# A change to a kernel

A Trainium2 kernel in Tile. Each change is traced through the code before it is run; then its result is given, and at the end why.

## The reference

~~~python
import numpy as np
def setup_inputs():
    batch, heads, seq, dim = (8, 12, 1024, 64)
    return {'Q': np.random.randn(batch, heads, seq, dim).astype(np.float32), 'K': np.random.randn(batch, heads, seq, dim).astype(np.float32), 'V': np.random.randn(batch, heads, seq, dim).astype(np.float32), 'stride': 64}
def reference(Q: np.ndarray, K: np.ndarray, V: np.ndarray, stride: int) -> np.ndarray:
    batch, heads, seq, dim = Q.shape
    scale = 1.0 / np.sqrt(dim)
    result = np.zeros_like(V)
    for i in range(seq):
        attend_positions = np.arange(0, seq, stride)
        q = Q[:, :, i:i + 1, :].copy()
        k = K[:, :, attend_positions, :].copy()
        v = V[:, :, attend_positions, :].copy()
        scores = np.einsum('bhqd,bhkd->bhqk', q, k) * scale
        weights = np.exp(scores - np.max(scores, axis=-1, keepdims=True))
        weights = weights / (np.sum(weights, axis=-1, keepdims=True) + 1e-10)
        result[:, :, i, :] = np.einsum('bhqk,bhkd->bhqd', weights, v)[:, :, 0, :]
    return result.astype(np.float32)
import numpy as _np_drawn
_drawn = setup_inputs
def setup_inputs():
    _np_drawn.random.seed(228257001)
    return _drawn()
~~~

## The kernel

This version passes the check below. Lines that stand in the diff are not repeated here, as marked.

~~~python
import dataclasses
import math
from contextlib import ExitStack
import concourse.bass as bass
import concourse.tile as tile
from concourse import bass_utils, mybir
from concourse._compat import with_exitstack
FP32 = mybir.dt.float32
BF16 = mybir.dt.bfloat16
I16 = mybir.dt.int16
I32 = mybir.dt.int32
AF = mybir.ActivationFunctionType
ALU = mybir.AluOpType
def _ap_with(ap: bass.AP, new_ap, extra_offset: int = 0) -> bass.AP:
    return dataclasses.replace(
        ap, ap=[list(p) for p in new_ap], offset=ap.offset + extra_offset
    )
def _copy(nc, out: bass.AP, in_: bass.AP):
    sides = [
        mybir.BassSymbolicTensorAccessPattern(
            ap=side.ap, dtype=side.dtype, bass_ap=side,
            is_dma=True, for_custom_bir_dma=True,
        )
        for side in (in_, out)
    ]
    return nc.sync.add_instruction(
        mybir.InstDMACopy(
            name=nc.get_next_instruction_name(), engine=mybir.EngineType.SP,
            ins=sides[:1], outs=sides[1:], queue="qSPDynamicHW",
            mode="Copy",
        )
# ... lines 32 to 41 stand in the diff
            deps.add(self.writer.get(k))
            own.add(self.writer.get(k))
        for k in writes:
            deps.update(self.readers.get(k, ()))
            deps.add(self.writer.get(k))
            own.add(self.writer.get(k))
        deps.discard(None)
        for k in reads:
# ... lines 50 to 58 stand in the diff
        known = {e: {} for e in self.ENGINES}
        before = {e: {} for e in self.ENGINES}
        signals = set()
        carriers = {}
        for i, o in enumerate(self.ops):
            if o["gate"]:
                carriers.setdefault(o["gate"], []).append(i)
        def learn(e, d):
# ... lines 67 to 87 stand in the diff
                    waits.append(d)
                learn(e, d)
            o["waits"], o["gates"] = waits, gate_waits
            signals.update(waits)
            done = dict(known[e])
            if o["lane"] == e:
                for k, v in before[e].items():
                    done[k] = max(done.get(k, -1), v)
                before[e] = done
            done[o["lane"]] = i
            o["done"] = done
# ... lines 99 to 114 stand in the diff
            "POOL": nc.gpsimd, "SP": nc.sync,
        }
# ... lines 117 to 141 stand in the diff
def kernel_body(
    ctx: ExitStack,
    tc: tile.TileContext,
    Q: bass.AP,
    K: bass.AP,
    V: bass.AP,
    stride: int,
    out: bass.AP,
):
    nc = tc.nc
    B, H, S, D = Q.shape
    NK = S // stride
    scale = 1.0 / math.sqrt(D)
    P = 128
    HG = 4
# ... lines 157 to 168 stand in the diff
    k_raw = sb.tile([P, NC, D], FP32, name="k_raw")
    v_raw = sb.tile([P, NC, D], FP32, name="v_raw")
    k_bf = sb.tile([P, NC, D], BF16, name="k_bf")
# ... lines 172 to 197 stand in the diff
            nc, qn[g % QBUFS],
            _ap_with(Q, [[HG * SD // n, n], [1, HG * SD // n]], g * HG * SD),
        ), writes=[f"qn{g % QBUFS}{h}" for h in range(2)], lane=f"q{g % QBUFS}")
    kv_src = [[stride * D, P], [2 * HG * SD, NC], [1, D]]
    def load_rows(name, tile_, src, lane):
        op("SP", lambda: nc.sync.dma_start(tile_, _ap_with(src, kv_src)),
           writes=[name], lane=lane)
    load_rows("k_raw", k_raw, K, f"out{OBUFS - 2}")
    load(0)
    load_rows("v_raw", v_raw, V, f"out{OBUFS - 1}")
    for g in range(1, QBUFS):
        load(g)
    op("POOL", lambda: nc.gpsimd.memset(identity, 0.0), writes=["identity"])
    op("POOL", lambda: nc.gpsimd.affine_select(
# ... lines 212 to 236 stand in the diff
    halves = (slice(0, 4), slice(4, NC))
    def key_rows(m):
        part = halves[m]
        op("ACT", lambda: nc.scalar.copy(k_bf[:, part], k_raw[:, part]),
           reads=["k_raw"], writes=[f"k_bf{m}"])
        op("DVE", lambda: nc.vector.transpose(
            k_r[:, part].rearrange("p n d -> p (n d)").bitcast(I32),
            k_bf[:, part].rearrange("p n d -> p (n d)").bitcast(I32),
# ... lines 245 to 251 stand in the diff
        )
        op(e, lambda: fn(
            k_t[dst : dst + 32, 2 * part.start + c : 2 * part.stop : 2, :, col : col + NK],
            k_r[src : src + 32, part].rearrange(
# ... lines 256 to 352 stand in the diff
    for s in range(4):
        keys(0, 0, s)
    for s in range(4):
        keys(1, 0, s)
    cast(0)
    transpose(0)
    for s in range(4):
        keys(0, 1, s)
    for s in range(4):
# ... lines 362 to 453 stand in the diff
        nc.clear_and_free_semaphores(sems)
    tc.no_sync_barrier()
    end = send(NG - 1, 1)
    tc.declare_no_dep(end.ins, landed, reason="waits for the older stores alone")
_INS = ['Q', 'K', 'V', 'stride']
_OUTS = [((8, 12, 1024, 64), 'float32')]
_NUMBERS = {'stride': 64}
def kernel(**inputs):
    import numpy as _np
    import concourse.bacc as _bacc
    import concourse.tile as _tile
    from concourse import mybir as _mybir
    from concourse.bass_utils import run_bass_kernel_spmd as _run
    nc = _bacc.Bacc("TRN2", target_bir_lowering=False, num_devices=1)
    arrays, args = {}, []
    for name in _INS:
        if name in _NUMBERS:
            args.append(_NUMBERS[name])
            continue
        a = _np.ascontiguousarray(inputs[name])
        if a.dtype.kind in "iu":
            a = a.astype(_np.int64)
        arrays[f"in_{name}_dram"] = a
        args.append(nc.dram_tensor(f"in_{name}_dram", a.shape, _mybir.dt.from_np(a.dtype), kind="ExternalInput").ap())
    for i, (shape, dtype) in enumerate(_OUTS):
        dt = _mybir.dt.from_np(_np.dtype(dtype))
        args.append(nc.dram_tensor(f"out_{i}_dram", shape, dt, kind="ExternalOutput").ap())
    with _tile.TileContext(nc) as tc:
        kernel_body(tc, *args)
    r = _run(nc, [arrays], core_ids=[0])
    got = tuple(r.results[0][f"out_{i}_dram"] for i in range(len(_OUTS)))
    return got[0]
~~~

## The check

Each version is built for the chip and then run in the instruction-level simulator with its race detector on. The run must end, and the outputs must be finite and agree with the reference within bounds. A version can fail by a data race, a semaphore race, a deadlock, NaN or inf, wrong values, a read of memory that it has not written, or a refusal by the build. The simulator fills memory that was never written with NaN and refuses most reads of bytes that still belong to an earlier tile. Tile gives a tile its slot at its first write; tiles of one tag take their slots in the order in which the code first writes them, while other ready work may be reordered; a deadlock over slots is found when the kernel is built.

## Change 1, to the kernel above

~~~diff
--- before.py
+++ after.py
@@ -32,10 +32,13 @@
     )
 class Program:
     ENGINES = ("PE", "DVE", "ACT", "POOL", "SP")
-    def __init__(self, nc, tc):
+    LOOPS = ("PE", "DVE")
+    def __init__(self, nc, tc, period, turns):
         self.nc, self.tc, self.ops = nc, tc, []
+        self.period, self.turns = period, turns
         self.writer, self.readers = {}, {}
-    def op(self, engine, fn, reads=(), writes=(), after=(), lane=None, gate=None, gates=(), looped=False, last=False):
+        self.steady = False
+    def op(self, engine, fn, reads=(), writes=(), after=(), lane=None, gate=None, gates=(), turn=None, last=False):
         i = len(self.ops)
         deps, own = set(after), set()
         for k in reads:
@@ -50,9 +53,12 @@
             self.readers.setdefault(k, []).append(i)
         for k in writes:
             self.writer[k], self.readers[k] = i, []
+        steady = self.period * self.turns
+        looped = engine in self.LOOPS and turn is not None and 0 <= turn < steady
         self.ops.append(dict(
-            engine=engine, fn=fn, lane=lane or engine, deps=deps, own=own,
-            gate=gate, gates=gates, last=last, looped=looped or engine == "PE",
+            engine=engine, fn=fn, lane=lane or engine, deps=deps, own=own, turn=turn,
+            gate=gate, gates=gates, last=last, looped=looped, first=not self.steady,
+            later=engine in self.LOOPS and turn is not None and turn >= steady,
         ))
         return i
     def plan(self):
@@ -67,21 +73,24 @@
             for k, v in self.ops[d]["done"].items():
                 known[e][k] = max(known[e].get(k, -1), v)
         for i, o in enumerate(self.ops):
-            e, waits, gate_waits = o["engine"], [], list(o["gates"])
-            for gate, n in o["gates"]:
-                assert carriers[gate][n - 1] < i, (i, gate, n)
-                learn(e, carriers[gate][n - 1])
+            e, waits, gate_waits = o["engine"], [], []
+            for d in o["gates"]:
+                assert d < i and self.ops[d]["gate"], (i, d)
+                gate = self.ops[d]["gate"]
+                gate_waits.append((gate, carriers[gate].index(d) + 1))
+                learn(e, d)
             for d in sorted(o["deps"], reverse=True):
                 p = self.ops[d]
                 if p["lane"] == e and (e == "PE" or d not in o["own"]):
                     continue
                 if known[e].get(p["lane"], -1) >= d:
                     continue
-                assert not o["looped"], ("needs more gates", i, e, d, p["lane"])
+                assert not (o["looped"] or o["later"] or e == "PE"), ("needs more gates", i, e, d, p["lane"])
                 while d is not None and self.ops[d]["gate"]:
                     later = (j for j in range(d + 1, i) if self.ops[j]["lane"] == p["lane"])
                     d = next(later, None)
                 if d is None:
+                    assert p["lane"] == e and o["first"], ("only a gate", i, e, p["gate"])
                     d = self.ops.index(p)
                     gate_waits.append((p["gate"], carriers[p["gate"]].index(d) + 1))
                 else:
@@ -99,16 +108,15 @@
         counts = {}
         for i, o in enumerate(self.ops):
             transfer = o["lane"] != o["engine"]
-            o["step"] = 16 if transfer else int(i in signals or o["engine"] == "PE" or o["last"])
+            o["step"] = 16 if transfer else int(i in signals or o["looped"] or o["later"] or o["last"])
             if o["gate"]:
                 assert not transfer and i not in signals, (i, o)
                 o["step"] = 0
-            assert o["step"] or o["gate"] or not o["looped"], (i, o)
             if o["step"]:
                 counts[o["lane"]] = counts.get(o["lane"], 0) + o["step"]
             o["count"] = counts.get(o["lane"], 0)
         return counts, list(carriers)
-    def emit(self, loops):
+    def emit(self):
         nc = self.nc
         engines = {
             "PE": nc.tensor, "DVE": nc.vector, "ACT": nc.scalar,
@@ -117,25 +125,51 @@
         counts, names = self.plan()
         sems = {lane: nc.alloc_semaphore(f"at_{lane}") for lane in counts}
         gates = {name: nc.alloc_semaphore(f"gate_{name}") for name in names}
+        taken = {}
+        def put(o, back, *args):
+            engine = engines[o["engine"]]
+            for gate, n in o["gates"]:
+                engine.wait_ge(gates[gate], n - back.get(gate, 0))
+            for d in o["waits"]:
+                p = self.ops[d]
+                engine.wait_ge(sems[p["lane"]], p["count"])
+            r = o["fn"](*args)
+            if o["gate"]:
+                r.then_inc(gates[o["gate"]], 1)
+            elif o["step"]:
+                r.then_inc(sems[o["lane"]], o["step"])
         with self.tc.tile_critical(no_gpsimd_drain=True):
             for e in ("ACT", "DVE", "POOL"):
                 engines[e].addr_align(128, max_nops=0)
             for o in self.ops:
-                if o["looped"]:
-                    continue
-                for gate, n in o["gates"]:
-                    engines[o["engine"]].wait_ge(gates[gate], n)
-                for d in o["waits"]:
-                    p = self.ops[d]
-                    engines[o["engine"]].wait_ge(sems[p["lane"]], p["count"])
-                r = o["fn"]()
-                if o["gate"]:
-                    r.then_inc(gates[o["gate"]], 1)
-                elif o["step"]:
-                    r.then_inc(sems[o["lane"]], o["step"])
-            nc.sync.wait_ge(sems["POOL"], counts["POOL"])
-            for loop in loops:
-                loop(sems, gates)
+                if not (o["looped"] or o["later"]):
+                    put(o, {})
+            nc.sync.wait_ge(sems["ACT"], counts["ACT"])
+            for e in self.LOOPS:
+                mine = [o for o in self.ops if o["engine"] == e and o["looped"]]
+                turns = [[o for o in mine if o["turn"] // self.period == t] for t in range(self.turns)]
+                waited = [[n for o in turn for n in o["gates"]] for turn in turns]
+                assert all(
+                    [o["gate"] for o in turn] == [o["gate"] for o in turns[0]] and
+                    [g for g, _ in w] == [g for g, _ in waited[0]]
+                    for turn, w in zip(turns, waited)
+                )
+                back = {g: m - n for (g, n), (_, m) in zip(waited[0], waited[1])}
+                assert all(
+                    m - n == t * back[g]
+                    for t, w in enumerate(waited) for (g, n), (_, m) in zip(waited[0], w)
+                )
+                with engines[e].Fori(0, self.turns) as turn:
+                    for o in turns[0]:
+                        put(o, {}, *([turn * self.period + o["turn"]] if e == "PE" else []))
+                    for gate, n in back.items():
+                        engines[e].sem_inc(gates[gate], -n)
+                for gate, n in back.items():
+                    assert gate not in taken
+                    taken[gate] = n * self.turns
+                for o in self.ops:
+                    if o["engine"] == e and o["later"]:
+                        put(o, taken, *([o["turn"]] if e == "PE" else []))
         stores = [(sems[lane], n) for lane, n in counts.items() if lane.startswith("out")]
         return stores, [*sems.values(), *gates.values()]
 @with_exitstack
@@ -157,12 +191,13 @@
     NG = B * H // HG
     NC = NG // 2
     SD = S * D
-    KW = P + NK
-    TURN = 4
-    ROUNDS = 8
-    assert B * H == NG * HG and S == 1024 and D == 64 and NK == 16 and NG % TURN == NG % ROUNDS == 0
+    HK = HG * NK
+    NT = 8
+    PERIOD = 2
+    assert B * H == NG * HG and S == 1024 and D == 64 and NK == 16 and NG % PERIOD == 0
     QBUFS = 10
     OBUFS = 8
+    AHEAD = 4
     sb = ctx.enter_context(tc.tile_pool(name="sb", bufs=1))
     ps = ctx.enter_context(tc.tile_pool(name="ps", bufs=1, space=bass.MemoryType.PSUM))
     edge = sb.tile([P, 32], FP32, name="edge")
@@ -172,26 +207,31 @@
     identity = sb.tile([P, P], BF16, name="identity")
     qn = [sb.tile([P, 32 * D], FP32, name=f"qn{i}") for i in range(QBUFS)]
     qb = [sb.tile([P, 32 * D], BF16, name=f"qb{i}") for i in range(2)]
-    out_all = [sb.tile([P, 2, 4, 8, D], FP32, name=f"out_sb{i}") for i in range(OBUFS // 2)]
+    out_all = [sb.tile([P, 2, HG, NT, D], FP32, name=f"out_sb{i}") for i in range(OBUFS // 2)]
     out_sb = [out_all[i // 2][:, i % 2] for i in range(OBUFS)]
     qt = [sb.tile([P, 32 * D], BF16, name=f"qt{i}") for i in range(2)]
-    rec = [sb.tile([P, 8, 4], FP32, name=f"rec{i}") for i in range(2)]
-    w_all = sb.tile([P, 2, 8, P], BF16, name="w_all")
-    v_all = sb.tile([P, 4, 4 * D + 4], BF16, name="v_all")
-    w_bufs, v_bufs = [w_all[:, i] for i in range(2)], [v_all[:, i] for i in range(4)]
-    k_t = sb.tile([P, NG + 1, 2, KW], BF16, name="k_t")
+    low = [sb.tile([P, NT * HG, NK], FP32, name=f"low{i}") for i in range(2)]
+    ex = [sb.tile([P, NT * HG, NK], FP32, name=f"ex{i}") for i in range(2)]
+    wn = [sb.tile([P, NT * HG, NK], BF16, name=f"wn{i}") for i in range(2)]
+    wt = [sb.tile([P, NT // 2, P], BF16, name=f"wt{i}") for i in range(2)]
+    top = sb.tile([P, NT * HG], FP32, name="top")
+    total = sb.tile([P, NT * HG], FP32, name="total")
+    rec = [sb.tile([P, NT * HG], FP32, name=f"rec{i}") for i in range(2)]
+    vm = [sb.tile([P, HG, D], BF16, name=f"vm{i}") for i in range(2)]
+    k_t = sb.tile([P, NG, 2, HK], BF16, name="k_t")
     k_r = sb.tile([P, NC, D], BF16, name="k_r")
     v_bf = sb.tile([P, NC, D], BF16, name="v_bf")
     v_rep = sb.tile([P, NC, 2, D], BF16, name="v_rep")
-    perm_v = sb.tile([P, 2, 2, 2, 2, NK], BF16, name="perm_v")
-    s_sel = sb.tile([P, 4], BF16, name="s_sel")
-    mask = sb.tile([P, 4, D], BF16, name="mask")
+    perm_v = sb.tile([P, 2, 2, HK], BF16, name="perm_v")
+    s_sel = sb.tile([P, HG], BF16, name="s_sel")
+    mask = sb.tile([P, HG, D], BF16, name="mask")
     sc_ps = [ps.tile([P, 512], FP32, name=f"sc{i}") for i in range(2)]
-    o_ps = [ps.tile([P, 3, 512], FP32, name=f"o{i}") for i in range(2)]
-    prog = Program(nc, tc)
+    wt_ps = [ps.tile([P, 512], FP32, name=f"wt_ps{i}") for i in range(2)]
+    o_ps = ps.tile([P, 4, 512], FP32, name="o")
+    prog = Program(nc, tc, PERIOD, (NG - 4) // PERIOD)
     op = prog.op
     stored = {}
-    blocks = ((0, 3), (3, 2), (5, 3))
+    did = {}
     def load(g):
         n = 32
         op("SP", lambda: _copy(
@@ -212,25 +252,17 @@
         out=identity, in_=identity, compare_op=ALU.not_equal, fill=1.0, base=0,
         pattern=[[-1, P]], channel_multiplier=1,
     ), reads=["identity"], writes=["identity"])
-    id_v = identity.rearrange("p (c b a k) -> p c b a k", c=2, b=2, a=2)
     for c in range(2):
-        for a in range(2):
-            op("POOL", lambda c=c, a=a: nc.gpsimd.tensor_copy(
-                out=perm_v[:, c, a],
-                in_=id_v[:, c, :, a].unsqueeze(2).to_broadcast([P, 2, 2, NK]),
-            ), reads=["identity"], writes=[f"perm{c}{a}"])
+        op("POOL", lambda c=c: nc.gpsimd.tensor_copy(
+            out=perm_v[:, c],
+            in_=identity[:, HK * c : HK * c + HK].unsqueeze(1).to_broadcast([P, 2, HK]),
+        ), reads=["identity"], writes=[f"perm{c}"])
     op("DVE", lambda: nc.vector.memset(k_t, 0.0),
-       writes=[f"k_t{m}{c}{s}" for m in range(2) for c in range(2) for s in range(4)],
-       gate="scaled")
-    op("DVE", lambda: nc.vector.memset(w_all, 0.0),
-       writes=[f"w{i}{a}" for i in range(2) for a in range(2)], gate="scaled")
+       writes=[f"k_t{m}{c}{s}" for m in range(2) for c in range(2) for s in range(4)])
     op("DVE", lambda: nc.vector.tensor_reduce(
         out=s_sel, in_=identity.rearrange("p (h s k) -> p s h k", h=2, s=4),
         op=ALU.max, axis=mybir.AxisListType.XY,
     ), reads=["identity"], writes=["s_sel"])
-    op("POOL", lambda: nc.gpsimd.tensor_copy(
-        out=v_all[:, :, 4 * D :], in_=s_sel.unsqueeze(1).to_broadcast([P, 4, 4])
-    ), reads=["s_sel"], writes=["ones"])
     op("POOL", lambda: nc.gpsimd.tensor_copy(
         out=mask, in_=s_sel.unsqueeze(2).to_broadcast([P, 4, D])
     ), reads=["s_sel"], writes=["mask"])
@@ -245,7 +277,8 @@
         ), reads=[f"k_bf{m}"], writes=[f"k_r{m}"])
     def keys(m, c, s):
         part = halves[m]
-        src, dst, col = 32 * (2 * c + s % 2), 32 * (2 * (s % 2) + s // 2), NK + 32 * s
+        hd = 2 * (s % 2) + s // 2
+        src, dst, col = 32 * (2 * c + s % 2), 32 * hd, NK * hd
         e, fn = (
             ("DVE", nc.vector.tensor_copy) if m else
             ("POOL", nc.gpsimd.tensor_copy) if s >= 2 else ("ACT", nc.scalar.copy)
@@ -256,97 +289,138 @@
                 "p n (a k f) -> p a n f k", a=2, f=2
             )[:, s // 2],
         ), reads=[f"k_r{m}"] + ["mask", "turn"] * (e == "POOL"),
-           writes=[f"k_t{m}{c}{s}"] + ["turn"] * (e == "POOL"), gate="copied" if (m, c, s) == (0, 1, 1) else None)
-    def value_sums(n):
-        rows = o_ps[n][:, 0:2, 0 : NC // 2 * D].rearrange("p c (n d) -> p c n d", d=D)
-        for c in range(2):
-            r = nc.tensor.matmul(
-                rows[:, c], lhsT=perm_v[:, c].rearrange("p a b e k -> p (a b e k)"),
-                rhs=v_bf[:, 6 * n : 6 * n + 6], start=True, stop=True,
-            )
-        return r
+           writes=[f"k_t{m}{c}{s}"] + ["turn"] * (e == "POOL"))
     def value_rows(n):
-        op("PE", None, reads=["v_bf"] + [f"perm{c}{a}" for c in range(2) for a in range(2)],
-           writes=[f"o{n}"], gates=[("masked", 1)], gate="out")
-        rows = o_ps[n][:, 0:2, 0 : NC // 2 * D].rearrange("p c (n d) -> p c n d", d=D)
+        rows = o_ps[:, 2 * n : 2 * n + 2, 0 : NC // 2 * D].rearrange("p c (n d) -> p c n d", d=D)
+        def sums():
+            for c in range(2):
+                r = nc.tensor.matmul(
+                    rows[:, c], lhsT=perm_v[:, c].rearrange("p a k -> p (a k)"),
+                    rhs=v_bf[:, 6 * n : 6 * n + 6], start=True, stop=True,
+                )
+            return r
+        i = op("PE", sums, reads=["v_bf", "perm0", "perm1"],
+               writes=[f"o{n}"], gates=[did["v_bf"]], gate="transposed")
         op("DVE", lambda: nc.vector.tensor_copy(
             out=v_rep[:, 6 * n : 6 * n + 6].rearrange("p n c d -> p c n d"), in_=rows
-        ), reads=[f"o{n}"], writes=[f"v_rep{n}"], gates=[("out", n + 1)])
+        ), reads=[f"o{n}"], writes=[f"v_rep{n}"], gates=[i])
     def values(g):
-        v = v_bufs[g % 4]
         op("POOL", lambda: nc.gpsimd.tensor_tensor(
-            out=v[:, 0 : 4 * D].rearrange("p (s d) -> p s d", s=4), in0=mask,
-            in1=v_rep[:, g // 2, g % 2].unsqueeze(1).to_broadcast([P, 4, D]),
+            out=vm[g % 2], in0=mask,
+            in1=v_rep[:, g // 2, g % 2].unsqueeze(1).to_broadcast([P, HG, D]),
             op=ALU.mult,
-        ), reads=["mask", "v_rep0", "v_rep1"], writes=[f"v{g % 4}"], gate="masked")
-    half = 16 * D
+        ), reads=["mask", "v_rep0", "v_rep1"], writes=[f"vm{g % 2}"])
+    cut = 5
     def cast(g):
-        q, b = qn[g % QBUFS], qb[g % 2]
-        op("ACT", lambda: nc.scalar.copy(b[:, half:], q[:, half:]),
+        q = qn[g % QBUFS].rearrange("p (j t d) -> p t j d", j=4, t=NT)
+        b = qb[g % 2].rearrange("p (t j d) -> p t j d", t=NT, j=4)
+        op("ACT", lambda: nc.scalar.copy(b[:, cut:], q[:, cut:]),
            reads=[f"qn{g % QBUFS}1"], writes=[f"qb{g % 2}1"])
-        op("POOL", lambda: nc.gpsimd.tensor_copy(out=b[:, 0:half], in_=q[:, 0:half]),
+        did["cast", g] = op("POOL", lambda: nc.gpsimd.tensor_copy(out=b[:, :cut], in_=q[:, :cut]),
            reads=[f"qn{g % QBUFS}0"] + [f"qb{g % 2}1"] * (g >= 2) + ["turn"] * (g < 2),
            writes=[f"qb{g % 2}0"] + ["turn"] * (g < 2), gate="cast")
-    def turn_over(g):
-        return nc.vector.transpose(qt[g % 2].bitcast(I32), qb[g % 2].bitcast(I32))
-    def transpose(g):
+    def transpose(g, i=None):
         k_in = {0: "00", 1: "01"}.get(g)
-        op("DVE", lambda: turn_over(g),
-           reads=[f"qb{g % 2}0", f"qb{g % 2}1"] + [f"k_t{k_in}{s}" for s in range(4) if k_in],
-           writes=[f"qt{g % 2}"], gate="turned", gates=[("cast", g + 1)], looped=g >= 2)
-    def scores(g):
-        s = g % 2
-        op("PE", None,
-           reads=[f"qt{g % 2}"] + [f"k_t{int(min(g, NG - 1) >= 8)}{g % 2}{i}" for i in range(4)],
-           writes=[f"sc{s}0", f"sc{s}1"], gates=[("turned", g + 1)])
-        if g == NG:
-            return
-        sc, w = sc_ps[s], w_bufs[g % 2]
-        for a in range(2):
-            wa = w[64 * a : 64 * a + 64]
-            op("ACT", lambda a=a, wa=wa: nc.scalar.activation(
-                out=_ap_with(wa, [wa.ap[0], [P, 8], [1, 2], [2, 32]], extra_offset=64 * a),
-                in_=sc[64 * a : 64 * a + 64].rearrange("p (t x q) -> p t x q", t=8, x=2),
-                func=AF.Exp, bias=0.0, scale=scale,
-            ), reads=[f"sc{s}{a}"], writes=[f"w{g % 2}{a}"], gate="raised" if a else None,
-               after=[stored[g - OBUFS]] if a and g >= OBUFS else [])
-    def parts(g, c):
-        i0, n = blocks[c]
-        r = rec[g % 2][:, i0 : i0 + n]
-        o = o_ps[(3 * g + c) % 2][:, 0:n, 0 : 4 * D].rearrange("p i (s d) -> p i s d", s=4)
-        to = out_sb[g % OBUFS][:, :, i0 : i0 + n].rearrange("p s i d -> p i s d")
-        return r, o, to, r.unsqueeze(3).to_broadcast([P, n, 4, D])
-    def outputs(g, c):
-        t = (3 * g + c) % 2
-        o_key, to_key = f"o{(3 * g + c) % 2}", f"out{g % OBUFS}{c}"
-        op("PE", None, reads=[f"w{g % 2}0", f"w{g % 2}1", f"v{g % 4}", "ones"], writes=[o_key],
-           gates=[
-               [("raised", g + 1), ("masked", g + 2), ("scaled", 2 * g + 2)],
-               [("copied", g + 1)], [("scaled", 2 * g + 3)],
-           ][c], gate="out")
-        r, o, to, by = parts(g, c)
-        r_key = f"rec{g % 2}{c}"
-        sums = op("DVE", None, reads=[o_key], writes=[r_key], gates=[("out", 3 * g + c + 3)],
-                  gate="own" if c < 2 else None, looped=True)
-        if c < 2:
-            op("DVE", None, reads=[o_key, r_key], writes=[to_key], gate="scaled",
-               gates=[("own", 2 * g + c + 1)], looped=True)
-        else:
-            op("ACT", lambda: nc.scalar.copy(to, o), reads=[o_key], writes=[to_key, f"copy{g}"],
-               after=[sums])
-            op("POOL", lambda: nc.gpsimd.tensor_tensor(out=to, in0=to, in1=by, op=ALU.mult),
-               reads=[to_key, r_key], writes=[to_key], last=g == NG - 1)
+        did["turned", g] = op(
+            "DVE", lambda: nc.vector.transpose(
+                qt[g % 2].bitcast(I32).rearrange("p (t q j) -> p t j q", t=NT, j=4),
+                qb[g % 2].bitcast(I32).rearrange("p (t j q) -> p t j q", t=NT, j=4),
+            ),
+            reads=[f"qb{g % 2}0", f"qb{g % 2}1"] + [f"k_t{k_in}{s}" for s in range(4) if k_in],
+            writes=[f"qt{g % 2}"], gate="turned", gates=[did["cast", g]], turn=i)
+    def scores(g, i=None):
+        def products(i=None):
+            k = g if i is None else i + 2
+            q = qt[g % 2]
+            for t in range(NT):
+                for f in range(2):
+                    r = nc.tensor.matmul(
+                        sc_ps[g % 2][:, HK * t : HK * t + HK],
+                        lhsT=q[:, 4 * D * t + f : 4 * D * (t + 1) : 2],
+                        rhs=k_t[:, k, f], start=f == 0, stop=f == 1,
+                    )
+            return r
+        did["scored", g] = op(
+            "PE", products, reads=[f"qt{g % 2}"] + [f"k_t{int(g >= 8)}{g % 2}{j}" for j in range(4)],
+            writes=[f"sc{g % 2}"], gates=[did["turned", g]], gate="scored", turn=i)
+    def lowered(g, i=None):
+        sc = sc_ps[g % 2].rearrange("p (x k) -> p x k", k=NK)
+        maxima = op("DVE", lambda: nc.vector.tensor_reduce(
+            out=top, in_=sc, op=ALU.max, axis=mybir.AxisListType.X,
+        ), reads=[f"sc{g % 2}"], writes=["top"], gates=[did["scored", g]], gate="own", turn=i)
+        op("DVE", lambda: nc.vector.tensor_tensor(
+            out=low[g % 2], in0=sc, in1=top.unsqueeze(2).to_broadcast([P, NT * HG, NK]),
+            op=ALU.subtract,
+        ), reads=[f"sc{g % 2}", "top"], writes=[f"low{g % 2}"], gates=[maxima], turn=i)
+    def raised(g):
+        did["raised", g] = op("ACT", lambda: nc.scalar.activation(
+            out=ex[g % 2], in_=low[g % 2], func=AF.Exp, bias=0.0, scale=scale,
+        ), reads=[f"low{g % 2}"], writes=[f"ex{g % 2}"], gate="raised")
+    def sums(g, i=None):
+        added = op("DVE", lambda: nc.vector.tensor_reduce(
+            out=total, in_=ex[g % 2], op=ALU.add, axis=mybir.AxisListType.X,
+        ), reads=[f"ex{g % 2}"], writes=["total"], gates=[did["raised", g]], gate="own", turn=i)
+        op("DVE", lambda: nc.vector.reciprocal(rec[g % 2], total),
+           reads=["total"], writes=[f"rec{g % 2}"], gates=[added], turn=i)
+    def weights(g):
+        did["weighed", g] = op("POOL", lambda: nc.gpsimd.tensor_tensor(
+            out=wn[g % 2], in0=ex[g % 2],
+            in1=rec[g % 2].unsqueeze(2).to_broadcast([P, NT * HG, NK]), op=ALU.mult,
+        ), reads=[f"ex{g % 2}", f"rec{g % 2}"], writes=[f"wn{g % 2}"], gate="weighed")
+    def across(g, i=None):
+        def products(i=None):
+            w = wn[g % 2].rearrange("p x k -> p (x k)")
+            for b in range(NT // 2):
+                r = nc.tensor.matmul(
+                    wt_ps[g % 2][:, P * b : P * b + P], lhsT=w[:, P * b : P * b + P],
+                    rhs=identity, start=True, stop=True,
+                )
+            return r
+        did["across", g] = op(
+            "PE", products, reads=[f"wn{g % 2}", "identity"], writes=[f"wt_ps{g % 2}"],
+            gates=[did["weighed", g]], gate="transposed", turn=i)
+    def weight_rows(g, i=None):
+        did["evened", g] = op("DVE", lambda: nc.vector.tensor_copy(
+            out=wt[g % 2], in_=wt_ps[g % 2].rearrange("p (b q) -> p b q", b=NT // 2),
+        ), reads=[f"wt_ps{g % 2}"], writes=[f"wt{g % 2}"], gates=[did["across", g]], gate="evened", turn=i)
+    def outputs(g, i=None):
+        for n in range(2):
+            def products(i=None, n=n):
+                for t in range(4 * n, 4 * n + 4):
+                    rows = slice(HK * (t % 2), HK * (t % 2) + HK)
+                    r = nc.tensor.matmul(
+                        o_ps[:, t // 2, HG * D * (t % 2) : HG * D * (t % 2) + HG * D],
+                        lhsT=wt[g % 2][rows, t // 2],
+                        rhs=vm[g % 2][rows].rearrange("p h d -> p (h d)"),
+                        start=True, stop=True,
+                    )
+                return r
+            gates = [did["evened", g], did["sent", g - 1]]
+            op("PE", products, reads=[f"wt{g % 2}", f"vm{g % 2}"], writes=[f"o{n}"],
+               gates=[] if n else gates, turn=i)
+    def evict(g):
+        alone = g + 1 + AHEAD >= NG
+        for n in range(2):
+            i = op("ACT", lambda n=n: nc.scalar.copy(
+                out_sb[g % OBUFS][:, :, 4 * n : 4 * n + 4].rearrange("p h t d -> p t h d"),
+                o_ps[:, 2 * n : 2 * n + 2].rearrange("p b (t h d) -> p (b t) h d", t=2, h=HG),
+            ), reads=[f"o{n}"], writes=[f"out{g % OBUFS}{n}"],
+               after=[stored[g - OBUFS]] if g >= OBUFS and not n else [],
+               gate="sent" if n and not alone else None, last=n == 1 and g + 1 == NG)
+        if alone and g + 1 < NG:
+            i = op("ACT", lambda: nc.scalar.nop(), reads=[f"out{g % OBUFS}1"], gate="sent")
+        did["sent", g] = i
     def send(g, n):
         o = out_sb[g % OBUFS]
         return _copy(
             nc,
-            _ap_with(out, [[16 * D, P], [2 * SD, 2 * n], [1, 16 * D]], g * HG * SD),
+            _ap_with(out, [[NT * D, P], [SD, HG * n], [1, NT * D]], g * HG * SD),
             _ap_with(o, [o.ap[0], [1, 1], [1, 32 * n * D]]),
         )
     def store(g, n):
         both = range(g, g + n)
         sent = op("SP", lambda: send(g, n), lane=f"out{g % OBUFS}",
-                  reads=[f"out{i % OBUFS}{c}" for i in both for c in range(3)])
+                  reads=[f"out{i % OBUFS}{c}" for i in both for c in range(2)])
         stored.update((i, sent) for i in both)
     key_rows(0)
     key_rows(1)
@@ -362,92 +436,46 @@
         keys(1, 1, s)
     scores(0)
     cast(1)
-    op("POOL", lambda: nc.gpsimd.tensor_copy(out=v_bf, in_=v_raw), reads=["v_raw"],
-       writes=["v_bf"], gate="masked")
+    did["v_bf"] = op("POOL", lambda: nc.gpsimd.tensor_copy(out=v_bf, in_=v_raw),
+                     reads=["v_raw"], writes=["v_bf"], gate="weighed")
+    lowered(0)
+    raised(0)
+    transpose(1)
     value_rows(0)
-    transpose(1)
     value_rows(1)
-    values(0)
-    values(1)
     cast(2)
-    for g in range(NG):
-        transpose(g + 2)
-        if g + 3 < NG:
-            cast(g + 3)
-        elif g + 1 < NG:
-            op("POOL", lambda: nc.gpsimd.nop(), reads=[f"out{(g - 1) % OBUFS}2"], gate="cast")
-        if g + 2 < NG:
-            values(g + 2)
-        scores(g + 1)
-        for c in range(3):
-            outputs(g, c)
-        if g + 1 < NG:
-            op("ACT", lambda: nc.scalar.nop(), reads=[f"copy{g}"], gate="copied")
-        if g + QBUFS < NG:
-            load(g + QBUFS)
-        if g < NG - QBUFS or g == NG - 2:
+    did["sent", -1] = op("ACT", lambda: nc.scalar.nop(), gate="sent")
+    prog.steady = True
+    for i in range(-1, NG):
+        if i >= 0:
+            weight_rows(i, i)
+        if i + 3 < NG:
+            transpose(i + 3, i)
+        if i + AHEAD < NG:
+            cast(i + AHEAD)
+        if i + 1 < NG:
+            sums(i + 1, i)
+        if i + 2 < NG:
+            scores(i + 2, i)
+            lowered(i + 2, i)
+        if i + 1 < NG:
+            values(i + 1)
+            weights(i + 1)
+        g = i - 1
+        if 0 <= g < NG - QBUFS - AHEAD or g == NG - 2:
             store(g, 1)
-        elif g % 2 and g < NG - 2:
+        elif g % 2 and 0 <= g < NG - 2:
             store(g - 1, 2)
-    def dve_stream(sems, gates):
-        dve = nc.vector
-        with dve.Fori(0, NG // ROUNDS):
-            for j in range(ROUNDS):
-                dve.wait_ge(gates["cast"], j + 3)
-                turn_over(j).then_inc(gates["turned"], 1)
-                for c in range(3):
-                    r, o, to, by = parts(j, c)
-                    dve.wait_ge(gates["out"], 3 * j + c + 3)
-                    sums = dve.reciprocal(r, o_ps[(3 * j + c) % 2][:, 0 : blocks[c][1], 4 * D : 4 * D + 4])
-                    if c == 2:
-                        sums.then_inc(sems["DVE"], 1)
-                        continue
-                    sums.then_inc(gates["own"], 1)
-                    dve.wait_ge(gates["own"], 2 * j + c + 1)
-                    dve.tensor_tensor(out=to, in0=o, in1=by, op=ALU.mult).then_inc(gates["scaled"], 1)
-            for name, n in (("cast", 1), ("out", 3), ("own", 2)):
-                dve.sem_inc(gates[name], -n * ROUNDS)
-    def pe_stream(sems, gates):
-        pe = nc.tensor
-        def score_products(g, k):
-            for e in range(2):
-                for f in range(2):
-                    r = pe.matmul(
-                        sc_ps[g % 2], lhsT=k_t[:, k, f, NK * (1 - e) : NK * (1 - e) + P],
-                        rhs=_ap_with(
-                            qt[g % 2], [qt[g % 2].ap[0], [D, 8], [16 * D, 2], [2, 32]],
-                            extra_offset=8 * D * e + f,
-                        ),
-                        start=e + f == 0, stop=e + f == 2,
-                    )
-            r.then_inc(sems["PE"], 1)
-        pe.wait_ge(gates["turned"], 1)
-        score_products(0, 0)
-        pe.wait_ge(gates["masked"], 1)
-        for n in range(2):
-            value_sums(n).then_inc(gates["out"], 1)
-        with pe.Fori(0, NG // TURN) as turn:
-            for j in range(TURN):
-                pe.wait_ge(gates["turned"], j + 2)
-                score_products(j + 1, turn * TURN + (j + 1))
-                for c, (i0, n) in enumerate(blocks):
-                    if c == 0:
-                        pe.wait_ge(gates["raised"], j + 1)
-                        pe.wait_ge(gates["masked"], j + 2)
-                    if c == 1:
-                        pe.wait_ge(gates["copied"], j + 1)
-                    else:
-                        pe.wait_ge(gates["scaled"], 2 * j + 2 + c // 2)
-                    for i in range(n):
-                        r = pe.matmul(
-                            o_ps[(3 * j + c) % 2][:, i, 0 : 4 * D + 4],
-                            lhsT=w_bufs[j % 2][:, i0 + i], rhs=v_bufs[j % 4],
-                            start=True, stop=True,
-                        )
-                    r.then_inc(gates["out"], 1)
-            for name, n in (("turned", 1), ("raised", 1), ("masked", 1), ("scaled", 2), ("copied", 1)):
-                pe.sem_inc(gates[name], -n * TURN)
-    pending, sems = prog.emit([dve_stream, pe_stream])
+        if i >= 0:
+            outputs(i, i)
+            evict(i)
+        if i + 2 < NG:
+            raised(i + 2)
+        if i + 1 < NG:
+            across(i + 1, i)
+        for g in range(QBUFS if i < 0 else i + AHEAD + QBUFS, min(i + AHEAD + QBUFS + 1, NG)):
+            load(g)
+    pending, sems = prog.emit()
     with tc.tile_critical(sync_engine=mybir.EngineType.Pool, no_gpsimd_drain=True) as landed:
         for sem, n in pending:
             nc.gpsimd.wait_ge(sem, n)
~~~

### Trace

1. The hunks, in order.
   - `Program` takes `period, turns`. `gates` now names op indices, `looped` follows `turn`, and `later` marks tail turns.
   - `plan` turns gate ops into counts. Its "needs more gates" assert now covers every looped, later or PE op.
   - `emit` builds the DVE and PE loops from the op list, with `sem_inc(gates[gate], -n)` per turn and `taken` for the tail.
   - Tiles: `low, ex, wn, wt, top, total, rec, vm` are new and `k_t` is `[P, 24, 2, 64]`. PSUM is `sc` x2, `wt_ps` x2, `o_ps` of four banks.
   - `perm_v`, `keys`, `value_rows`, `values`, `cast` and `transpose` are re-laid.
   - `scores`, `lowered`, `raised`, `sums`, `weights`, `across`, `weight_rows`, `outputs` and `evict` form a max-subtracted softmax.
   - `send`/`store` change layout, and the main loop runs `i` from -1 to 23.

2. Space. PSUM is 1+1+1+1+4 = 8 banks of 8. SBUF per partition: `qn` 80 KiB, `out_all` 64, `qb` and `qt` 8 each, `low` and `ex` 4 each, `wn` and `wt` 2 each, `k_t` 6, raw rows 6, the rest about 12. That is about 196 KiB against roughly 208 usable, so it fits.

3. Does the query layout reach the right rows? Partition 32h+r of `qn` holds sequence rows 32r+8j+t. `qb` orders them (t, j, d). The int32 transpose writes word t*128 + 4r + j on partition 32h + d//2. The slice `q[:, 4*D*t + f : 4*D*(t+1) : 2]` therefore has column m = 4r+j, which is row 8m+t. `send` writes `[NT*D, P]`, eight rows per partition, which agrees.

4. Keys: source block 2c+s%2, half s//2, is head 2(s%2)+s//2 = `hd`. It lands on partitions 32hd, columns 16hd, so `k_t` is block diagonal over the zero memset. In `scores`, t=0..7 each run f=0 with `start` and then f=1. Per the Trainium skill's PSUM page a start clears the bank's bits but not its data. The groups are sequential, so no partial sum is lost.

5. Values: `perm_v[:, c]` copies identity columns 64c..64c+63 twice, so `v_rep` row 64a+16h+k holds the value of head h, key k. `mask` keeps its own head. `wt` row 64(t%2)+16h+k of block t//2 meets the same row of `vm`. Values are right.

6. Do gate counts repeat by turn? `transposed`: `value_rows` 1 and 2, `across(0)` 3, so `weight_rows(i)` waits i+3. `cast(i+3)` is i+4, `raised(i+1)` is i+2, `turned(i+2)` is i+3, `evened(i)` is i+1. `sent(-1)` is 1, so `outputs(i)` waits i+1. `own`: lowered(0) 1, sums(0) 2, lowered(1) 3, sums(1) 4, hence 4 per two-trip turn. Steady turns are 0..19, ten loops. In the loops, DVE alone waits cast, scored, own, raised and transposed; PE alone waits turned, weighed, evened and sent. Tail i=20 subtracts `taken`, giving for `weight_rows(20)` 23-20 = 3. Consistent.

7. Would "needs more gates" fire?
   - `weight_rows(i)` must know outputs(i-2): across(i) follows outputs(i-1) on PE.
   - `transpose(i+3)` must know scores(i+1): across(i) comes after it. The ACT half is known since POOL's cast reads `qb..1`.
   - `rec` must know weights(i-1): across(i) learned weights(i), also at i=21 and 22 where casts have ended.
   - `low` must know raised(i): sums(i+1) learned raised(i+1).
   - `scores(i+2)` must know low(i): turned(i+2) is later.
   - `outputs` must know values(i): across(i) learned weights(i), which follows it. Its bank WAR is met by `sent(i-1)`.
   - `across(i+1)` must know weight_rows(i-1): evened(i).
   
   None fires.

8. Once `prog.steady` is set, gated producers whose reader is on ACT, POOL or SP and does not already know them need a later ungated op. cast(3) finds the `v_rep` copies. A store after a gated `evict(g)` finds cast(g+5); when g+5 >= 24, `alone` leaves the evict ungated. `load(i+14)` after cast(i+4) finds values(i+1). The `nop` gate in the tail reads `out..1`, so a wait on ACT's own semaphore stands before it. The skill's warning about nop increments is answered by that wait.

9. Deadlock? Every wait names an earlier op, and each engine keeps program order through prologue, loop and tail. First trip i=0, middle i=10 and last i=23 have no back reference. Stores: 0..9 singly, pairs 10-11 to 20-21, then 22 singly. The last `send` follows SP's wait on the final ACT count, reached by evict(23) with `last=True`.

10. Operands: GpSimd touches no PSUM, and `low` takes one PSUM input. Reciprocal, activation and `tensor_reduce` stay in fp32. First reads of `ex`, `rec`, `wn`, `wt` and `vm` each follow their write.

11. PE writes to `o_ps`. `rows = slice(HK*(t%2), HK*(t%2)+HK)` gives t=0 partitions 0..63 and t=1 partitions 64..127, so the two matmuls contract over different row groups. Their outputs are `o_ps[:, t//2, ...]`: t=0 takes bank 0 columns 0..255, t=1 takes bank 0 columns 256..511. The pairs (2,3), (4,5), (6,7) share banks 1, 2, 3 likewise. Does something order t=0 and t=1? They stand back to back in one `products`, with no wait between, and only the last result `r` increments. The Trainium skill's TensorE page says tiles in different row groups run concurrently, starting about 4 ns apart. Its PSUM page says different row tiles may not access one bank at the same time, that software must synchronise them, and that two such writes into one bank and quadrant raise a collision. Program order on TensorE thus does not close this. Replaced code used full 128-row operands, `w_bufs[j % 2][:, i0 + i]`, so this exposure is new.

12. Other shared banks: `scores`, `across` and `value_rows` use all 128 rows, so no row tile differs. ACT reads `o_ps` only after PE's count, and PE rewrites only after `sent`.

13. Weighing: layout, counts, asserts and buffer reuse close. What remains is the pair of row tiles in one PSUM bank in every `outputs`, with nothing between them. The forecast is a PSUM bank conflict first met at outputs(0). The doubt is whether the detector treats consecutive PE matmuls as ordered, in which case the version would pass.

Verdict before the run: it fails with a data race (chance of passing: 46 in 100).

### Result

The version failed with a data race.

~~~text
PsumBankConflict: PSUM bank conflict (core 0): PE WRITE(o_109) and the earlier PE WRITE(o_109) both use PSUM bank 4, partitions 0-31, and nothing orders them: the earlier instruction is PE instruction #57 and engine PE is only synchronized with PE instructions through #40. PSUM collision: two Tensor Engine matmuls from different row tiles (stationary operands at SBUF partitions 0 and 64, tiling mode 64x128) write the same PSUM bank quadrant (partitions 0-127 and 0-127) without ordering. The PE array runs different row tiles of one tiling mode concurrently; on trn2 this is NRT error 1004 (PSUM_COLLISION) at 4 or more fp32 columns per matmul and silently wrong sums at 1-2 columns.
Prior Instruction I-668 :  PE Matmult wait:S[gate_sent]>=1 out=[dt.float32@o_109_set:[[2048, 128], [1, 256]]] in=[dt.bfloat16@vm0_96_set:[[256, 64], [1, 256]], dt.bfloat16@wt0_90_set:[[512, 64], [1, 128]]] start_tensor_calc=True stop_tensor_calc=True tile_size=(64, 128) tile_position=(0, 0) 
Current Instruction I-669 :  PE Matmult out=[dt.float32@o_109_set+256:[[2048, 128], [1, 256]]] in=[dt.bfloat16@vm0_96_set+16384:[[256, 64], [1, 256]], dt.bfloat16@wt0_90_set+32768:[[512, 64], [1, 128]]] start_tensor_calc=True stop_tensor_calc=True tile_size=(64, 128) tile_position=(64, 0) 
~~~

## Trying a fix

Step 11 found this fault. I-668 and I-669 are its t=0 and t=1 products, at row tiles (0, 0) and (64, 0), sharing PSUM bank 4, the first bank of `o_ps`. Each bank needs one row tile, so `n` should select both the row half and the bank pair.

~~~diff
--- before.py
+++ after.py
@@ -387,9 +387,9 @@
         for n in range(2):
             def products(i=None, n=n):
-                for t in range(4 * n, 4 * n + 4):
-                    rows = slice(HK * (t % 2), HK * (t % 2) + HK)
+                rows = slice(HK * n, HK * n + HK)
+                for j in range(NT // 2):
                     r = nc.tensor.matmul(
-                        o_ps[:, t // 2, HG * D * (t % 2) : HG * D * (t % 2) + HG * D],
-                        lhsT=wt[g % 2][rows, t // 2],
+                        o_ps[:, 2 * n + j // 2, HG * D * (j % 2) : HG * D * (j % 2) + HG * D],
+                        lhsT=wt[g % 2][rows, j],
                         rhs=vm[g % 2][rows].rearrange("p h d -> p (h d)"),
                         start=True, stop=True,
@@ -403,5 +403,5 @@
         for n in range(2):
             i = op("ACT", lambda n=n: nc.scalar.copy(
-                out_sb[g % OBUFS][:, :, 4 * n : 4 * n + 4].rearrange("p h t d -> p t h d"),
+                out_sb[g % OBUFS][:, :, n : NT : 2].rearrange("p h t d -> p t h d"),
                 o_ps[:, 2 * n : 2 * n + 2].rearrange("p b (t h d) -> p (b t) h d", t=2, h=HG),
             ), reads=[f"o{n}"], writes=[f"out{g % OBUFS}{n}"],
~~~

Product `j` of half `n` is t=2j+n. Rows 0..63 now write only banks 0 and 1 of `o_ps`, and rows 64..127 only banks 2 and 3, in every group. `evict` keeps three free dimensions and writes t=n, n+2, n+4, n+6, so the stored order holds. Keys, gates, counts and space stay the same. The remaining risk is a semaphore or value fault in the new pipeline that stopping at outputs(0) hid. Chance of passing: 85 in 100.

The patched version passed the check.

The pass confirms that outputs and evictions agree in the new order, and that nothing hidden behind outputs(0) fails this check; the patched version was not run on a chip. The patch cures the fault: the two row halves write separate banks, with no wait added and no part of the change given up. "Each bank needs one row tile" is too strong, since a wait between the two would also do. The printed code shows no other place to mend.

## Why change 1 failed

The rule is on the Trainium skill's PSUM page: two TensorE row tiles must not write one bank quadrant at once, and software must keep them apart. The replaced kernel used all 128 rows in its output products, so it had one row tile and queue order was enough.

A run on the chip would be expected to go wrong too: the page reports error 1004 at 4 or more fp32 columns, and here there are 256 (this kernel not run on a chip).

The trace in hindsight. The forecast was right, and step 11 decided it. Recounted, these hold: own gates 4 per turn, steady turns 0 to 19, the tail's 23-20 = 3, eight PSUM banks. Step 1 is wrong in one detail: it lists `rec` among the new tiles, but the replaced code already had `rec` tiles of `[P, 8, 4]`, which the change only reshapes to `[P, NT * HG]`; this has no bearing on the verdict. Step 13's doubt, whether "the detector treats consecutive PE matmuls as ordered", is settled: it does not where different row tiles of one tiling mode write the same PSUM bank and quadrant. The build's asserts in step 7 did not fire, since the program reached the simulator, and the patched version ran to its end with the same gates. Step 7 is wrong in one detail: `sent(-1)` is a bare `nop` that waits for nothing, so at i=0 it does not order the reuse of `o_ps`; `evened(0)`, which follows the `v_rep` copies on DVE, does. Step 10 is wrong in one detail: the `tensor_reduce` that writes `s_sel` reads and writes bf16, which is harmless since it takes a maximum of zeros and ones. Neither touches the verdict.

To carry over. When a change slices a matmul's contraction rows into parts at different start partitions, check that matmuls of different row tiles of one tiling mode do not write the same PSUM bank and quadrant without a wait or an explicit drain between them, since TensorE program order does not separate them.
